# A change to a kernel

A Trainium2 kernel in Tile for eight cores. Each change is traced through the code before it is run; then its result is given, and at the end why.

## The inputs

From the reference program:

~~~python
D_MODEL = 1024
BATCH = 1
SEQ = 512
DEPTH = 2
SSM_GROUP = 16
N_GROUPS = D_MODEL // SSM_GROUP
SSM_STATE = 64
N_HEADS = 16
HEAD_DIM = D_MODEL // N_HEADS
ATTN_DIM = N_HEADS * HEAD_DIM
D_FF = 4 * D_MODEL
Q_BLOCK = 128
N_A_LAYERS = DEPTH // 2
N_B_LAYERS = DEPTH - N_A_LAYERS
RMS_EPS = 1e-6
DT_MIN = 1e-3
DT_MAX = 1e-1
kernel_name = "s5_fox_yoco_hybrid_trunk"
_drawn_inputs = setup_float32
def setup_float32(seed: int = 0) -> dict:
    key = jax.random.key(0)
    ks = jax.random.split(key, 20)
    f32 = jnp.float32
    def nrm(k, shape, scale):
        return scale * jax.random.normal(k, shape, f32)
    x = nrm(ks[0], (BATCH, SEQ, D_MODEL), 1.0)
    mix_norm = 1.0 + nrm(ks[1], (DEPTH, D_MODEL), 0.05)
    mlp_norm = 1.0 + nrm(ks[2], (DEPTH, D_MODEL), 0.05)
    mlp_w1 = nrm(ks[3], (DEPTH, D_MODEL, D_FF), D_MODEL ** -0.5)
    mlp_w2 = nrm(ks[4], (DEPTH, D_FF, D_MODEL), 0.5 * D_FF ** -0.5)
    ssm_log_dt = jax.random.uniform(ks[5], (N_A_LAYERS, N_GROUPS), f32,
                                    math.log(DT_MIN), math.log(DT_MAX))
    ssm_a_re = -0.5 + nrm(ks[6], (N_A_LAYERS, N_GROUPS, SSM_STATE), 0.01)
    ssm_a_im = math.pi * jnp.arange(SSM_STATE, dtype=f32) + nrm(ks[7], (N_A_LAYERS, N_GROUPS, SSM_STATE), 0.01)
    ssm_b_re = nrm(ks[8], (N_A_LAYERS, N_GROUPS, SSM_STATE, SSM_GROUP), (2 * SSM_GROUP) ** -0.5)
    ssm_b_im = nrm(ks[9], (N_A_LAYERS, N_GROUPS, SSM_STATE, SSM_GROUP), (2 * SSM_GROUP) ** -0.5)
    ssm_c_re = nrm(ks[10], (N_A_LAYERS, N_GROUPS, SSM_GROUP, SSM_STATE), (2 * SSM_STATE) ** -0.5)
    ssm_c_im = nrm(ks[11], (N_A_LAYERS, N_GROUPS, SSM_GROUP, SSM_STATE), (2 * SSM_STATE) ** -0.5)
    ssm_d = nrm(ks[12], (N_A_LAYERS, D_MODEL), 1.0)
    ssm_w_glu = nrm(ks[13], (N_A_LAYERS, D_MODEL, 2 * D_MODEL), D_MODEL ** -0.5)
    kv_norm = 1.0 + nrm(ks[14], (D_MODEL,), 0.05)
    w_kvf = nrm(ks[15], (D_MODEL, 2 * ATTN_DIM + N_HEADS), D_MODEL ** -0.5)
    b_f = jax.random.uniform(ks[16], (N_HEADS,), f32, 0.5, 3.0)
    attn_wq = nrm(ks[17], (N_B_LAYERS, D_MODEL, ATTN_DIM), D_MODEL ** -0.5)
    attn_wo = nrm(ks[18], (N_B_LAYERS, ATTN_DIM, D_MODEL), ATTN_DIM ** -0.5)
    final_norm = 1.0 + nrm(ks[19], (D_MODEL,), 0.05)
    return {"x": x, "mix_norm": mix_norm, "mlp_norm": mlp_norm, "mlp_w1": mlp_w1, "mlp_w2": mlp_w2,
            "ssm_log_dt": ssm_log_dt, "ssm_a_re": ssm_a_re, "ssm_a_im": ssm_a_im,
            "ssm_b_re": ssm_b_re, "ssm_b_im": ssm_b_im, "ssm_c_re": ssm_c_re, "ssm_c_im": ssm_c_im,
            "ssm_d": ssm_d, "ssm_w_glu": ssm_w_glu, "kv_norm": kv_norm, "w_kvf": w_kvf, "b_f": b_f,
            "attn_wq": attn_wq, "attn_wo": attn_wo, "final_norm": final_norm}
def setup_float32(seed=0):
    import zlib
    import numpy as np
    out = dict(_drawn_inputs(seed))
    spreads = {}
    factors = {'ssm_a_re': 8.0,
     'ssm_b_re': 3.267,
     'ssm_b_im': 3.243,
     'ssm_c_re': 3.226,
     'ssm_c_im': 3.295}
    for name, (base, spread) in spreads.items():
        noise = np.random.default_rng([zlib.crc32(name.encode()), seed]).standard_normal(out[name].shape)
        drawn = base * np.exp(spread * noise) if base else spread * noise
        out[name] = __import__('jax').numpy.asarray(drawn.astype(out[name].dtype))
    for name, factor in factors.items():
        out[name] = (out[name] * factor).astype(out[name].dtype)
    return out
def setup_inputs():
    return {k: jnp.asarray(v).astype(jnp.bfloat16) for k, v in setup_float32(0).items()}
~~~

## The kernel

This version passes the check below. Parts that the changes do not touch are left out, as marked.

~~~python
from concourse import mybir
import concourse.bass as bass
from concourse.masks import make_identity
G = [list(range(8))]
ALL = ("core_a", "core_b", "hbm")
BF = mybir.dt.bfloat16
F32 = mybir.dt.float32
ACT = mybir.ActivationFunctionType
ALU = mybir.AluOpType
AX = mybir.AxisListType
NB = 4
TB = 512 // NB
NQ = TB // 128
MAGIC = 12582912.0
TWO_PI = 6.28318
# ... lines 16 to 21 stand in the diff
        "mlp_norm": (None, ALL),
        "mlp_w1": (None, None, ALL),
        "mlp_w2": (None, ALL, None),
        "ssm_log_dt": (None, ALL),
        "ssm_a_re": (None, ALL, None),
# ... lines 27 to 36 left out
def bc(ap, shape):
    return ap.to_broadcast(shape)
# ... lines 39 to 42 left out
def body(tc, nc, ins, outs, sb, ps):
    s5c = tc.sbuf_pool(name="s5", bufs=1)
    s5 = s5c.__enter__()
    pe, ve, ac, po, sy = nc.tensor, nc.vector, nc.scalar, nc.gpsimd, nc.sync
    def mm(name="mm"):
        return ps.tile([128, 512], F32, name=name, tag="mm")
# ... lines 49 to 82 stand in the diff
    sy.dma_start(out=wg[:, :, 0:128], in_=glu[:, :, bass.ds(pid * 128, 128)])
    sy.dma_start(out=nrmo[:], in_=ins["mlp_norm"][:, :])
    sy.dma_start(out=nrm8[:, 0], in_=ins["mix_norm"][1].rearrange("(k p) -> k p", p=128))
    sy.dma_start(out=nrm8[:, 1], in_=ins["kv_norm"][:].rearrange("(k p) -> k p", p=128))
    w1 = [sb.tile([128, 8, 512], BF, name=f"w1_{l}") for l in range(2)]
    w2 = [sb.tile([128, 4, 1024], BF, name=f"w2_{l}") for l in range(2)]
    wq = sb.tile([128, 8, 128], BF, name="wq")
    wkk = sb.tile([128, 8, 128], BF, name="wkk")
    wv = sb.tile([128, 8, 130], BF, name="wv")
    wo = sb.tile([128, 8, 128], BF, name="wo")
    for l in range(2):
# ... lines 94 to 99 left out
        if l == 0:
# ... lines 101 to 106 left out
            sy.dma_start(out=bfb[:], in_=ins["b_f"][bass.ds(pid * 2, 2)].partition_broadcast(128))
            sy.dma_start(out=gfin[:], in_=ins["final_norm"][:].partition_broadcast(128))
    ident = sb.tile([128, 128], BF, name="ident")
    make_identity(nc, ident[:])
    kvec = s5.tile([128, 80], F32, name="kvec")
# ... lines 112 to 127 stand in the diff
    ve.memset(o16[:], 1.0 / 16)
    epst = sb.tile([128, 1], F32, name="epst")
# ... lines 130 to 141 stand in the diff
    ze, ue, he, oe, u3e, re0, re1 = (ex(n) for n in ("ze", "ue", "he", "oe", "u3e", "re0", "re1"))
    st = [[sb.tile([128, TB], BF, name=f"st{s}{b}") for b in range(NB)] for s in range(3)]
# ... lines 144 to 150 stand in the diff
            inc = cc.remote_dma_broadcast_einops(out[:], in_, remote_sem=sm_, repeat=pat)
            cc.wait_inc(sm_, inc, acquire=[out[:]])
        def a2a(out, in_, pat="R P S F -> S P R F"):
# ... lines 154 to 159 stand in the diff
        aa = s5.tile([128, 2, 8], F32, name="aa")
# ... lines 161 to 296 stand in the diff
        pe.transpose(pc[0:64, 128:256], Cg[:, 1], ident[:])
        pe.transpose(pc[64:128, 128:256], Cg[:, 0], ident[:])
        Ca = s5.tile([128, 8, 16], BF, name="Ca")
# ... lines 300 to 393 stand in the diff
        def W(shape, dt_, name, bufs=None):
            return wk.tile(shape, dt_, name=name, tag=name)
        def pers(shape, dt_, name):
            return [sb.tile(shape, dt_, name=f"{name}{b}") for b in range(NB)]
        h1, h2, h3 = (pers([128, TB], F32, n) for n in ("h1_", "h2_", "h3_"))
        h3b = pers([128, TB], BF, "h3b_")
# ... lines 400 to 408 stand in the diff
            ve.tensor_copy(t[:], p[0:16, 0:TB])
            gather(dst, t[:], "R p f -> S (R p) f")
        def stat_bc(dst):
            p = mm()
            pe.matmul(p[:, 0:TB], lhsT=o16[:], rhs=dst[:], start=True, stop=True)
# ... lines 414 to 418 left out
        def stage_g(b):
            p = mm()
            for c0 in (128, 0):
# ... lines 422 to 436 stand in the diff
                for k in range(8):
                    pe.matmul(p[:, f * 128:(f + 1) * 128], lhsT=w1[l][:, k, f * 128:(f + 1) * 128], rhs=ub[:, k], start=k == 0, stop=k == 7)
            rl = W([128, 4, TB], BF, "rl")
# ... lines 440 to 448 stand in the diff
                for di in range(4):
                    d = hf * 4 + di
                    for k in range(4):
                        pe.matmul(p[:, di * 128:(di + 1) * 128], lhsT=w2[0][:, k, d * 128:(d + 1) * 128], rhs=aT[:, k], start=k == 0, stop=k == 3)
                dst = pb[:, hf * 4:hf * 4 + 4].rearrange("p d t -> p (d t)")
                if hf:
                    ac.copy(dst, p[:])
# ... lines 456 to 461 stand in the diff
            ve.tensor_scalar(ms[:], pst[:, 0:TB], 1.0 / 1024, EPS, ALU.mult, ALU.add)
            r2 = W([128, TB], F32, "r2")
            ve.reciprocal(r2[:], ms[:])
            p = mm()
            for r in range(8):
                pe.matmul(p[:, 0:TB], lhsT=ident[:], rhs=re0[b][:, r], start=r == 0, stop=r == 7)
            t = W([128, TB], F32, "t")
            ve.tensor_tensor(t[:], p[:, 0:TB], r2[:], ALU.mult)
            ve.tensor_tensor(h2[b][:], t[:], h1[b][:], ALU.add)
# ... lines 471 to 477 stand in the diff
            ln = W([128, TB], F32, "ln")
            ac.activation(ln[:], pst[:, 0:TB], ACT.Ln, scale=1.0 / 1024, bias=epst[:])
            rb = W([128, TB], F32, "rb")
            ac.activation(rb[:], ln[:], ACT.Exp, scale=-0.5)
# ... lines 482 to 502 left out
            ac.activation(vv[:, b], p[:, 0:128], ACT.Copy, scale=rt[:])
            p = mm()
            for (w, c0) in ((wkk, 0), (wq, 128)):
                for k in range(8):
# ... lines 507 to 512 stand in the diff
                pe.matmul(o, lhsT=bc(hi[:, h:h + 1], [128, 128]), rhs=triu[:], start=True, stop=False)
                pe.matmul(o, lhsT=bc(lo[:, h:h + 1], [128, 128]), rhs=triu[:], start=False, stop=True)
            for h in range(2):
                dst = pF[:, h, b * 128:(b + 1) * 128]
# ... lines 517 to 524 left out
            for h in range(2):
                hs = slice(64 * h, 64 * h + 64)
                p = mm()
                pe.matmul(p[:, 0:n], lhsT=qT[b][hs], rhs=kT[hs, 0:n], start=True, stop=False)
                pe.matmul(p[:, n - 128:n], lhsT=ident[:], rhs=cmask[:], start=False, stop=True)
                sS = W([128, 512], F32, "sS")
                ve.tensor_tensor_reduce(sS[:, 0:n], p[:, 0:n], pF[:, h, 0:n], 1.0, 3e38, ALU.add, ALU.min, m[:, h:h + 1])
# ... lines 532 to 538 stand in the diff
                ve.reciprocal(rl_[:], l[:, h:h + 1])
                dgl = W([128, 128], BF, "dgl")
                ve.tensor_scalar(dgl[:], ident[:], rl_[:], None, ALU.mult)
                ptp = mm()
                for j in range(b + 1):
                    pe.matmul(ptp[:, j * 128:(j + 1) * 128], lhsT=pps[h][:, j * 128:(j + 1) * 128], rhs=dgl[:], start=True, stop=True)
                pts = W([128, 512], BF, "pts")
                if h:
# ... lines 547 to 557 stand in the diff
                pe.matmul(p[:, 0:TB], lhsT=wo[:, k], rhs=oe[b][:, k], start=k == 0, stop=k == 7)
            ve.tensor_tensor(h3[b][:], p[:, 0:TB], h2[b][:], ALU.add)
# ... lines 560 to 569 stand in the diff
            r2t = W([128, 1], F32, "r2t")
            ve.reciprocal(r2t[:], mt[:])
            pb = W([128, 8, TB], BF, "pb")
            for hf in range(2):
                p = mm()
                for k in range(4):
                    pe.matmul(p[:], lhsT=aT[:, k], rhs=w2[1][:, k, hf * 512:(hf + 1) * 512], start=k == 0, stop=k == 3)
                dst = pb[:, hf * 4:hf * 4 + 4].rearrange("p d t -> p (d t)")
                if hf:
                    ac.activation(dst, p[:], ACT.Copy, scale=r2t[:])
# ... lines 580 to 585 stand in the diff
                pe.matmul(p[:, 0:TB], lhsT=ident[:], rhs=re1[b][:, r], start=r == 0, stop=False)
            pe.matmul(p[:, 0:TB], lhsT=h3b[b][:], rhs=ident[:], start=False, stop=True)
# ... lines 588 to 590 left out
            ac.activation(junk[:], p[:, 0:TB], ACT.Square, accum_out=stc[:])
            ve.tensor_tensor(fb[:, 0:128], p[:, 0:TB], gfin[:], ALU.mult)
# ... lines 593 to 598 stand in the diff
            lf = W([128, 1], F32, "lf")
            ac.activation(lf[:], ssum[:], ACT.Ln, scale=1.0 / 1024, bias=epst[:])
            rf = W([128, 1], F32, "rf")
            ac.activation(rf[:], lf[:], ACT.Exp, scale=-0.5)
            ot = W([128, 8, 128], BF, "ot")
# ... lines 604 to 622 stand in the diff
~~~

## The check

Each version is built for the chip and then run in the instruction-level simulator with its race detector on. The run must end, and the outputs must be finite and agree with the reference within bounds. A version can fail by a data race, a semaphore race, a deadlock, NaN or inf, wrong values, a read of memory that it has not written, or a refusal by the build. The simulator fills memory that was never written with NaN and refuses most reads of bytes that still belong to an earlier tile. Tile gives a tile its slot at its first write; tiles of one tag take their slots in the order in which the code first writes them, while other ready work may be reordered; a deadlock over slots is found when the kernel is built.

## Change 1, to the kernel above

~~~diff
--- before.py
+++ after.py
@@ -16,6 +16,9 @@
 INV_2PI = 0.15915494309189535
 EPS = 1e-6
 NEG = -1e30
+XL = 2.3
+def PRIO(stage, b, started):
+    return (not started, stage, b)
 def input_shard_spec():
     return {
         "x": (None, None, ALL),
@@ -49,34 +52,31 @@
     def mmb(name="mmb"):
         return ps.tile([128, 1024], BF, name=name, tag="mm")
     LNEXP = "natural_log_exp_and_others"
-    ac.preload_act_table_set(LNEXP)
     xj = s5.tile([64, 8, 128], BF, name="xj")
     ab = s5.tile([8, 2, 2, 64], BF, name="ab")
     ldt = s5.tile([128, 8], BF, name="ldt")
     B1 = s5.tile([128, 8, 16], BF, name="B1")
-    B2 = s5.tile([128, 8, 16], BF, name="B2")
     gmb = s5.tile([128, 128], BF, name="gmb")
+    g8 = s5.tile([8, 16], BF, name="g8")
+    d8 = s5.tile([8, 16], BF, name="d8")
     Cg = s5.tile([128, 2, 64], BF, name="Cg")
-    dsk = s5.tile([64, 128], BF, name="dsk")
     nrm8 = s5.tile([8, 2, 128], BF, name="nrm8")
     nrmo = s5.tile([2, 128], BF, name="nrmo")
     gfin = sb.tile([128, 128], BF, name="gfin")
     bfb = sb.tile([128, 2], BF, name="bfb")
-    bre = ins["ssm_b_re"][0].rearrange("g p c -> p g c")
-    bim = ins["ssm_b_im"][0].rearrange("g p c -> p g c")
-    sy.dma_start(out=ldt[:], in_=ins["ssm_log_dt"][0].partition_broadcast(128))
-    sy.dma_start(out=ab[:, 0], in_=bc(ins["ssm_a_re"][0].unsqueeze(1), [8, 2, 64]))
-    sy.dma_start(out=ab[:, 1], in_=bc(ins["ssm_a_im"][0].unsqueeze(1), [8, 2, 64]))
-    sy.dma_start(out=xj[:], in_=ins["x"][0].rearrange("(j t) c -> j t c", t=8))
-    sy.dma_start(out=B1[0:64], in_=bre)
-    sy.dma_start(out=B1[64:128], in_=bim)
-    sy.dma_start(out=B2[0:64], in_=bim)
-    sy.dma_start(out=B2[64:128], in_=bre)
+    ac.dma_start(out=xj[:], in_=ins["x"][0].rearrange("(j t) c -> j t c", t=8))
+    ac.dma_start(out=ab[:, 0], in_=bc(ins["ssm_a_re"][0].unsqueeze(1), [8, 2, 64]))
+    ac.dma_start(out=ab[:, 1], in_=bc(ins["ssm_a_im"][0].unsqueeze(1), [8, 2, 64]))
+    ac.dma_start(out=ldt[:], in_=ins["ssm_log_dt"][0].partition_broadcast(128))
+    ac.preload_act_table_set(LNEXP)
     pid = nc.sync.partition_id()
+    sy.dma_start(out=B1[0:64], in_=ins["ssm_b_re"][0].rearrange("g p c -> p g c"))
+    sy.dma_start(out=B1[64:128], in_=ins["ssm_b_im"][0].rearrange("g p c -> p g c"))
     sy.dma_start(out=gmb[:], in_=ins["mix_norm"][0, bass.ds(pid * 128, 128)].partition_broadcast(128))
     sy.dma_start(out=Cg[:, 0], in_=ins["ssm_c_re"][0].rearrange("g c p -> (g c) p"))
     sy.dma_start(out=Cg[:, 1], in_=ins["ssm_c_im"][0].rearrange("g c p -> (g c) p"))
-    sy.dma_start(out=dsk[:], in_=ins["ssm_d"][0].partition_broadcast(64))
+    sy.dma_start(out=d8[:], in_=ins["ssm_d"][0].rearrange("(g c) -> g c", c=16))
+    sy.dma_start(out=g8[:], in_=ins["mix_norm"][0, bass.ds(pid * 128, 128)].rearrange("(g c) -> g c", c=16))
     wg = sb.tile([128, 8, 256], BF, name="wg")
     glu = ins["ssm_w_glu"][0].rearrange("(k p) f -> p k f", p=128)
     sy.dma_start(out=wg[:, :, 128:256], in_=glu[:, :, bass.ds(pid * 128 + 1024, 128)])
@@ -112,16 +112,17 @@
     po.iota(kvec[:, 0:8], pattern=[[-1, 8]], base=7, channel_multiplier=0, allow_small_or_imprecise_dtypes=True)
     po.iota(kvec[:, 8:16], pattern=[[1, 8]], base=1, channel_multiplier=0, allow_small_or_imprecise_dtypes=True)
     po.iota(kvec[:, 16:80], pattern=[[8, 64]], base=0, channel_multiplier=0, allow_small_or_imprecise_dtypes=True)
-    sgn = sb.tile([128, 1], F32, name="sgn")
+    sgn = s5.tile([128, 1], F32, name="sgn")
     ve.memset(sgn[0:64], 1.0)
     ve.memset(sgn[64:128], -1.0)
-    sg2 = sb.tile([128, 1], F32, name="sg2")
+    sg2 = s5.tile([128, 1], F32, name="sg2")
     ve.memset(sg2[0:64], -1.0)
     ve.memset(sg2[64:128], 1.0)
-    hpi = sb.tile([128, 1], F32, name="hpi")
+    tps = s5.tile([128, 1], F32, name="tps")
+    ve.memset(tps[0:64], TWO_PI)
+    ve.memset(tps[64:128], -TWO_PI)
+    hpi = s5.tile([128, 1], F32, name="hpi")
     ve.memset(hpi[:], 1.5707963)
-    magt = sb.tile([128, 1], F32, name="magt")
-    ve.memset(magt[:], MAGIC)
     ones = sb.tile([128, 128], BF, name="ones")
     ve.memset(ones[:], 1.0)
     o16 = sb.tile([128, 128], BF, name="o16")
@@ -130,12 +131,14 @@
     ve.memset(epst[:], EPS)
     P = s5.tile([128, 8, 15, 16], BF, name="P")
     po.memset(P[:, :, 8:15, :], 0.0)
-    triu = sb.tile([128, 128], BF, name="triu")
-    po.memset(triu[:], 1.0)
-    po.affine_select(out=triu[:], in_=triu[:], compare_op=ALU.is_ge, fill=0.0, base=0, pattern=[[1, 128]], channel_multiplier=-1)
-    cmask = sb.tile([128, 128], BF, name="cmask")
-    po.memset(cmask[:], 0.0)
-    po.affine_select(out=cmask[:], in_=cmask[:], compare_op=ALU.is_ge, fill=-NEG, base=0, pattern=[[-1, 128]], channel_multiplier=1)
+    S3 = [128, 8, 64]
+    sc = s5.tile(S3, BF, name="sc")
+    ss = s5.tile(S3, BF, name="ss")
+    ve.memset(sc[:, :, 0:1], 0.0)
+    ve.memset(ss[:, :, 0:1], 0.0)
+    perm = s5.tile([128, 128], BF, name="perm")
+    ve.tensor_copy(perm[:, 0:64], ident[:, 64:128])
+    ve.tensor_copy(perm[:, 64:128], ident[:, 0:64])
     def ex(name):
         return [sb.tile([128, 8, TB], BF, name=f"{name}{b}") for b in range(NB)]
     sme = sb.tile([64, 8, 8], F32, name="sme")
@@ -144,7 +147,9 @@
     FW = 130
     fe = [sb.tile([128, 8, FW], BF, name=f"fe{b}") for b in range(NB)]
     every = [sme] + ze + ue + he + oe + u3e + re0 + re1 + fe + st[0] + st[1] + st[2]
-    with tc.collective(replica_groups=G, shared_outs=[t[:] for t in every], sems=len(every)) as cc:
+    ET = mybir.EngineType
+    with tc.collective(replica_groups=G, shared_outs=[t[:] for t in every], sems=len(every)) as cc, \
+            tc.manual_schedule(engines={ET.PE, ET.Activation, ET.DVE, ET.Pool}):
         semi = iter(cc.sems)
         def gather(out, in_, pat="R p f -> S p R f"):
             sm_ = next(semi)
@@ -154,6 +159,16 @@
             sm_ = next(semi)
             inc = cc.remote_dma_broadcast_einops(out[:], in_, remote_sem=sm_, rearrange=pat)
             cc.wait_inc(sm_, inc, acquire=[out[:]])
+        S4 = [128, 8, 8, 16]
+        S5D = [128, 8, 8, 8, 2]
+        SP2 = [128, 8, 8, 2]
+        def outer(eng, out, E2, X):
+            eng.tensor_tensor(out.rearrange("p g t (c two) -> p g t c two", two=2),
+                              bc(E2[:].unsqueeze(3), S5D),
+                              bc(X[:].rearrange("p g (c two) -> p g c two", two=2).unsqueeze(2), S5D), ALU.mult)
+        px = mmb()
+        for t in range(8):
+            pe.transpose(px[:, t * 64:(t + 1) * 64], xj[:, t], ident[0:64, 0:64])
         pa = mmb()
         pe.transpose(pa[:, 0:8], ab[:, 0].rearrange("g a p -> g (a p)"), ident[0:8, 0:8])
         pe.transpose(pa[:, 8:16], ab[:, 1].rearrange("g a p -> g (a p)"), ident[0:8, 0:8])
@@ -161,136 +176,71 @@
         ve.tensor_copy(aa[:], pa[:, 0:16].rearrange("p (a g) -> p a g", a=2))
         are, aim = aa[:, 0], aa[:, 1]
         dt = s5.tile([128, 8], F32, name="dt")
+        xsq = s5.tile([128, 512], BF, name="xsq")
         ac.activation(dt[:], ldt[:], ACT.Exp)
+        ac.activation(xsq[:], px[:, 0:512], ACT.Square)
+        ad = s5.tile([128, 8], F32, name="ad")
+        ve.tensor_tensor(ad[:], are, dt[:], ALU.mult)
         th = s5.tile([128, 8], F32, name="th")
         ve.scalar_tensor_tensor(th[:], aim, INV_2PI, dt[:], ALU.mult, ALU.mult)
-        thm = s5.tile([128, 8], F32, name="thm")
-        ve.tensor_scalar(thm[:], th[:], MAGIC, None, ALU.add)
-        thf = s5.tile([128, 8], F32, name="thf")
-        ve.scalar_tensor_tensor(thf[:], thm[:], MAGIC, th[:], ALU.subtract, ALU.subtract)
-        ad = s5.tile([128, 8], F32, name="ad")
-        ve.tensor_tensor(ad[:], are, dt[:], ALU.mult)
         exk = s5.tile([128, 8, 16], F32, name="exk")
         ve.tensor_tensor(exk[:], bc(ad[:].unsqueeze(2), [128, 8, 16]), bc(kvec[:, 0:16].unsqueeze(1), [128, 8, 16]), ALU.mult)
         Em = s5.tile([128, 8, 16], F32, name="Em")
         ac.activation(Em[:], exk[:], ACT.Exp)
         ac.preload_act_table_set("trig_and_small")
-        def phases(name, c0, c1, act_add):
-            n = c1 - c0
-            S = [128, 8, n]
-            tau, tM, fr, fa, sn, cs = (s5.tile(S, F32, name=f"{name}{i}") for i in range(6))
-            ve.tensor_tensor(tau[:], bc(thf[:].unsqueeze(2), S), bc(kvec[:, c0:c1].unsqueeze(1), S), ALU.mult)
-            if act_add:
-                ac.activation(tM[:], tau[:], ACT.Identity, bias=magt[:])
-            else:
-                ve.tensor_scalar(tM[:], tau[:], MAGIC, None, ALU.add)
-            ve.scalar_tensor_tensor(fr[:], tM[:], MAGIC, tau[:], ALU.subtract, ALU.subtract)
-            ac.activation(sn[:], fr[:], ACT.Sin, scale=TWO_PI)
-            ac.activation(fa[:], fr[:], ACT.Abs)
-            ac.activation(cs[:], fa[:], ACT.Sin, bias=hpi[:], scale=-TWO_PI)
-            return sn, cs
-        snk, csk = phases("pk", 0, 16, False)
-        SP2 = [128, 8, 8, 2]
+        thm = s5.tile([128, 8], F32, name="thm")
+        ve.tensor_scalar(thm[:], th[:], MAGIC, None, ALU.add)
+        thf = s5.tile([128, 8], F32, name="thf")
+        ve.scalar_tensor_tensor(thf[:], thm[:], MAGIC, th[:], ALU.subtract, ALU.subtract)
+        pss = mm()
+        for t in range(8):
+            pe.matmul(pss[0:64, t:t + 1], lhsT=xsq[:, t * 64:(t + 1) * 64], rhs=ones[:, 0:1], start=True, stop=True)
+        pB = mm()
+        pe.matmul(pB[:, 0:128], lhsT=perm[:], rhs=B1[:].rearrange("p g c -> p (g c)"), start=True, stop=True)
+        def phases(name, eng, c0, c1):
+            S = [128, 8, c1 - c0]
+            tau, tM, fr = (s5.tile(S, F32, name=f"{name}{i}") for i in range(3))
+            eng.tensor_tensor(tau[:], bc(thf[:].unsqueeze(2), S), bc(kvec[:, c0:c1].unsqueeze(1), S), ALU.mult)
+            eng.tensor_scalar(tM[:], tau[:], MAGIC, MAGIC, ALU.add, ALU.subtract)
+            eng.tensor_tensor(fr[:], tM[:], tau[:], ALU.subtract)
+            return fr
+        frk = phases("pk", ve, 0, 16)
+        xss = s5.tile([64, 8], F32, name="xss")
+        ve.tensor_copy(xss[:], pss[0:64, 0:8])
+        gather(sme, xss[:])
+        frc = phases("pc", po, 16, 80)
+        SK = [128, 8, 16]
+        snk, fak, csk = (s5.tile(SK, F32, name=f"sk{i}") for i in range(3))
+        ac.activation(snk[:], frk[:], ACT.Sin, scale=TWO_PI)
+        ac.activation(fak[:], frk[:], ACT.Abs)
+        ac.activation(csk[:], fak[:], ACT.Sin, bias=hpi[:], scale=-TWO_PI)
+        gv = gmb[:].rearrange("p (g c) -> p g c", g=8)
+        B1g = s5.tile([128, 8, 16], BF, name="B1g")
+        B2g = s5.tile([128, 8, 16], BF, name="B2g")
+        ve.scalar_tensor_tensor(B2g[:], pB[:, 0:128].rearrange("p (g c) -> p g c", g=8), sg2[:], gv, ALU.mult, ALU.mult)
+        ve.tensor_tensor(B1g[:], B1[:], gv, ALU.mult)
+        sm = s5.tile([128, 8, 8], F32, name="sm")
+        def s(i):
+            return sm[:, i]
+        den = s5.tile([128, 2, 8], F32, name="den")
+        ve.tensor_tensor(den[:], aa[:], aa[:], ALU.mult)
         ErP, EiP, ErV, EiV = (s5.tile(SP2, BF, name=f"E2_{i}") for i in range(4))
         E1 = s5.tile([128, 2, 8], F32, name="E1")
         def pairs(dst, tab, k0):
             ve.tensor_tensor(dst[:], bc(Em[:, :, k0:k0 + 8].unsqueeze(3), SP2), bc(tab[:, :, k0:k0 + 8].unsqueeze(3), SP2), ALU.mult)
-        S4 = [128, 8, 8, 16]
-        S5D = [128, 8, 8, 8, 2]
-        def outer(eng, out, E2, X):
-            eng.tensor_tensor(out.rearrange("p g t (c two) -> p g t c two", two=2),
-                              bc(E2[:].unsqueeze(3), S5D),
-                              bc(X[:].rearrange("p g (c two) -> p g c two", two=2).unsqueeze(2), S5D), ALU.mult)
-        px = mmb()
-        for t in range(8):
-            pe.transpose(px[:, t * 64:(t + 1) * 64], xj[:, t], ident[0:64, 0:64])
-        xsq = s5.tile([128, 512], BF, name="xsq")
-        ac.activation(xsq[:], px[:, 0:512], ACT.Square)
-        pss = mm()
-        for t in range(8):
-            pe.matmul(pss[0:64, t:t + 1], lhsT=xsq[:, t * 64:(t + 1) * 64], rhs=ones[:, 0:1], start=True, stop=True)
-        xss = s5.tile([64, 8], F32, name="xss")
-        ve.tensor_copy(xss[:], pss[0:64, 0:8])
-        gather(sme, xss[:])
-        xT = sb.tile([128, 64, 8], BF, name="xT")
-        ac.copy(xT[:].rearrange("c j t -> c t j"), px[:, 0:512].rearrange("c (t j) -> c t j", t=8))
-        gv = bc(gmb[:].rearrange("p (g c) -> p g c", g=8), [128, 8, 16])
-        B1g = s5.tile([128, 8, 16], BF, name="B1g")
-        B2g = s5.tile([128, 8, 16], BF, name="B2g")
-        ve.tensor_tensor(B1g[:], B1[:], gv, ALU.mult)
-        ve.scalar_tensor_tensor(B2g[:], B2[:], sg2[:], gv, ALU.mult, ALU.mult)
+        pt1 = s5.tile(S4, BF, name="pt1")
+        pt2 = s5.tile(S4, BF, name="pt2")
+        ve.tensor_tensor(s(0), den[:, 0], den[:, 1], ALU.add)
         pairs(EiP, snk, 0)
+        ve.reciprocal(s(1), s(0))
+        outer(ve, pt2[:], EiP, B2g)
         pairs(ErP, csk, 0)
         ve.tensor_tensor(E1[:, 0], Em[:, :, 8], csk[:, :, 8], ALU.mult)
         ve.tensor_tensor(E1[:, 1], Em[:, :, 8], snk[:, :, 8], ALU.mult)
-        pt1 = s5.tile(S4, BF, name="pt1")
-        pt2 = s5.tile(S4, BF, name="pt2")
-        outer(ve, pt2[:], EiP, B2g)
         outer(ve, pt1[:], ErP, B1g)
         ve.tensor_tensor(P[:, :, 0:8, :], pt1[:], pt2[:], ALU.add)
-        pw = mmb()
-        for g in range(8):
-            pe.transpose(pw[:, g * 128:(g + 1) * 128], P[:, g, 0:8, :].rearrange("p a c -> p (a c)"), ident[:])
-        Wa = s5.tile([128, 8, 128], BF, name="Wa")
-        Wb = s5.tile([128, 8, 128], BF, name="Wb")
-        pwv = pw[:].rearrange("p (g f) -> p g f", g=8)
-        ve.tensor_copy(Wa[:], pwv)
-        ac.copy(Wb[:, :, 0:64], pwv[:, :, 64:128])
-        ac.mul(Wb[:, :, 64:128], pwv[:, :, 0:64], -1.0)
-        xms = s5.tile([64, 8], F32, name="xms")
-        ve.tensor_reduce(xms[:], sme[:].rearrange("p r t -> p t r"), axis=AX.X, op=ALU.add)
-        xv = s5.tile([64, 8], F32, name="xv")
-        ve.tensor_scalar(xv[:], xms[:], 1.0 / 1024, EPS, ALU.mult, ALU.add)
-        I32 = mybir.dt.int32
-        ih = s5.tile([64, 8], I32, name="ih")
-        ve.tensor_scalar(ih[:], xv[:].bitcast(I32), 1, None, ALU.arith_shift_right)
-        ig = s5.tile([64, 8], I32, name="ig")
-        ve.tensor_scalar(ig[:], ih[:], -1.0, float(0x5F3759DF), ALU.mult, ALU.add)
-        y = ig[:].bitcast(F32)
-        for it in range(3):
-            a = s5.tile([64, 8], F32, name=f"nwa{it}")
-            b_ = s5.tile([64, 8], F32, name=f"nwb{it}")
-            yn = s5.tile([64, 8], F32, name=f"nwy{it}")
-            ve.tensor_tensor(a[:], y, y, ALU.mult)
-            ve.scalar_tensor_tensor(b_[:], a[:], -0.5, xv[:], ALU.mult, ALU.mult)
-            ve.scalar_tensor_tensor(yn[:], b_[:], 1.5, y, ALU.add, ALU.mult)
-            y = yn[:]
-        xr = y
-        X4 = [64, 8, 8, 16]
-        xh = s5.tile(X4, BF, name="xh")
-        xv4 = xj[:].rearrange("j t (g c) -> j g t c", g=8)
-        pu = mmb()
-        U = s5.tile([128, 8, 64], BF, name="U")
-        for hf in range(2):
-            gs = slice(hf * 4, hf * 4 + 4)
-            X4h = [64, 4, 8, 16]
-            ve.tensor_tensor(xh[:, gs], xv4[:, gs], bc(xr.unsqueeze(1).unsqueeze(3), X4h), ALU.mult)
-            for g in range(hf * 4, hf * 4 + 4):
-                pe.transpose(pu[:, g * 64:(g + 1) * 64], xh[:, g].rearrange("j t c -> j (t c)"), ident[0:64, 0:64])
-        ac.copy(U[:], pu[:, 0:512].rearrange("p (g j) -> p g j", g=8))
-        snc, csc = phases("pc", 16, 80, True)
-        CT, ST = csc[:], snc[:]
-        r8 = s5.tile([128, 8, 64], F32, name="r8")
-        po.tensor_copy(r8[:], bc(Em[:, :, 15:16], [128, 8, 64]))
-        po.memset(r8[:, :, 0:1], 0.0)
-        sm = s5.tile([128, 8, 8], F32, name="sm")
-        def s(i):
-            return sm[:, i]
         e1r, e1i = E1[:, 0], E1[:, 1]
-        den = s5.tile([128, 2, 8], F32, name="den")
-        ve.tensor_tensor(den[:], aa[:], aa[:], ALU.mult)
-        ve.tensor_tensor(s(0), den[:, 0], den[:, 1], ALU.add)
-        ve.reciprocal(s(1), s(0))
         fph = s5.tile([128, 2, 8], F32, name="fph")
-        ve.scalar_tensor_tensor(s(2), e1r, -1.0, are, ALU.add, ALU.mult)
-        ve.tensor_tensor(s(3), e1i, aim, ALU.mult)
-        ve.scalar_tensor_tensor(s(4), e1r, -1.0, aim, ALU.add, ALU.mult)
-        ve.tensor_tensor(s(5), e1i, are, ALU.mult)
-        ve.tensor_tensor(s(6), s(2), s(3), ALU.add)
-        ve.tensor_tensor(s(7), s(5), s(4), ALU.subtract)
-        ve.tensor_tensor(fph[:], sm[:, 6:8], bc(sm[:, 1:2], [128, 2, 8]), ALU.mult)
-        pr = bc(fph[:, 0].unsqueeze(2), [128, 8, 16])
-        pi = bc(fph[:, 1].unsqueeze(2), [128, 8, 16])
         pc = mmb()
         pe.transpose(pc[0:64, 0:128], Cg[:, 0], ident[:])
         pe.transpose(pc[64:128, 0:128], Cg[:, 1], ident[:])
@@ -300,94 +250,162 @@
         Cb = s5.tile([128, 8, 16], BF, name="Cb")
         ac.activation(Ca[:], pc[:, 0:128].rearrange("p (g c) -> p g c", g=8), ACT.Copy, scale=sgn[:])
         ac.activation(Cb[:], pc[:, 128:256].rearrange("p (g c) -> p g c", g=8), ACT.Copy, scale=-1.0)
+        dg8 = s5.tile([8, 8, 16], BF, name="dg8")
+        po.tensor_tensor(dg8[:], bc(d8[:].unsqueeze(1), [8, 8, 16]), bc(g8[:].unsqueeze(1), [8, 8, 16]), ALU.mult)
+        pe.transpose(pa[:, 16:24], dg8[:].rearrange("g t c -> g (t c)"), ident[0:8, 0:8])
+        dcol = s5.tile([128, 8], BF, name="dcol")
+        ac.copy(dcol[:], pa[:, 16:24])
+        Dd = s5.tile([128, 8, 128], BF, name="Dd")
+        po.tensor_tensor(Dd[:], bc(ident[:].unsqueeze(1), [128, 8, 128]), bc(dcol[:].unsqueeze(2), [128, 8, 128]), ALU.mult)
+        pw = mmb()
+        for g in range(8):
+            pe.transpose(pw[:, g * 128:(g + 1) * 128], P[:, g, 0:8, :].rearrange("p a c -> p (a c)"), ident[:])
+        Wa = s5.tile([128, 8, 128], BF, name="Wa")
+        pwv = pw[:].rearrange("p (g f) -> p g f", g=8)
+        xT = sb.tile([128, 64, 8], BF, name="xT")
+        CT, ST, SU = (s5.tile(S3, BF, name=n) for n in ("CT", "ST", "SU"))
+        fac = s5.tile(S3, F32, name="fac")
+        r8 = s5.tile(S3, F32, name="r8")
+        ac.copy(r8[:], bc(Em[:, :, 15:16], S3))
+        ac.activation(fac[:], frc[:], ACT.Abs)
+        ac.activation(CT[:], fac[:], ACT.Sin, bias=hpi[:], scale=-TWO_PI)
+        ac.copy(Wa[:, 4:8], pwv[:, 4:8])
+        ac.activation(SU[:], frc[:], ACT.Sin, scale=tps[:])
+        ac.activation(ST[:], frc[:], ACT.Sin, scale=TWO_PI)
+        xms = s5.tile([64, 8], F32, name="xms")
+        xv = s5.tile([64, 8], F32, name="xv")
+        I32 = mybir.dt.int32
+        ih = s5.tile([64, 8], I32, name="ih")
+        ig = s5.tile([64, 8], I32, name="ig")
+        pr = bc(fph[:, 0].unsqueeze(2), [128, 8, 16])
+        pi = bc(fph[:, 1].unsqueeze(2), [128, 8, 16])
         C1 = s5.tile([128, 8, 16], BF, name="C1")
         C2 = s5.tile([128, 8, 16], BF, name="C2")
         cq = s5.tile([128, 4, 8, 16], F32, name="cq")
-        ve.tensor_tensor(cq[:, 0], Ca[:], pr, ALU.mult)
-        ve.tensor_tensor(cq[:, 1], Cb[:], pi, ALU.mult)
-        ve.tensor_tensor(C1[:], cq[:, 0], cq[:, 1], ALU.add)
-        ve.tensor_tensor(cq[:, 2], Cb[:], pr, ALU.mult)
-        ve.tensor_tensor(cq[:, 3], Ca[:], pi, ALU.mult)
-        ve.tensor_tensor(C2[:], cq[:, 2], cq[:, 3], ALU.subtract)
+        def newton():
+            yield ve.tensor_reduce(xms[:], sme[:].rearrange("p r t -> p t r"), axis=AX.X, op=ALU.add)
+            yield ve.tensor_scalar(xv[:], xms[:], 1.0 / 1024, EPS, ALU.mult, ALU.add)
+            yield ve.tensor_scalar(ih[:], xv[:].bitcast(I32), 1, None, ALU.arith_shift_right)
+            yield ve.tensor_scalar(ig[:], ih[:], -1.0, float(0x5F3759DF), ALU.mult, ALU.add)
+            y = ig[:].bitcast(F32)
+            for it in range(3):
+                a, b_, yn = (s5.tile([64, 8], F32, name=f"nw{n}{it}") for n in "aby")
+                yield ve.tensor_tensor(a[:], y, y, ALU.mult)
+                yield ve.scalar_tensor_tensor(b_[:], a[:], -0.5, xv[:], ALU.mult, ALU.mult)
+                yield ve.scalar_tensor_tensor(yn[:], b_[:], 1.5, y, ALU.add, ALU.mult)
+                y = yn[:]
+            newton.y = y
+        def cphi():
+            yield ve.scalar_tensor_tensor(s(2), e1r, -1.0, are, ALU.add, ALU.mult)
+            yield ve.tensor_tensor(s(3), e1i, aim, ALU.mult)
+            yield ve.scalar_tensor_tensor(s(4), e1r, -1.0, aim, ALU.add, ALU.mult)
+            yield ve.tensor_tensor(s(5), e1i, are, ALU.mult)
+            yield ve.tensor_tensor(s(6), s(2), s(3), ALU.add)
+            yield ve.tensor_tensor(s(7), s(5), s(4), ALU.subtract)
+            yield ve.tensor_tensor(fph[:], sm[:, 6:8], bc(sm[:, 1:2], [128, 2, 8]), ALU.mult)
+            yield ve.tensor_tensor(cq[:, 0], Ca[:], pr, ALU.mult)
+            yield ve.tensor_tensor(cq[:, 1], Cb[:], pi, ALU.mult)
+            yield ve.tensor_tensor(C1[:], cq[:, 0], cq[:, 1], ALU.add)
+            yield ve.tensor_tensor(cq[:, 2], Cb[:], pr, ALU.mult)
+            yield ve.tensor_tensor(cq[:, 3], Ca[:], pi, ALU.mult)
+            yield ve.tensor_tensor(C2[:], cq[:, 2], cq[:, 3], ALU.subtract)
+        ng, cg = newton(), cphi()
+        live = [cg, ng]
+        while live:
+            for it_ in list(live):
+                if next(it_, None) is None:
+                    live.remove(it_)
+        xr = newton.y
+        ve.tensor_copy(Wa[:, 0:4], pwv[:, 0:4])
+        pairs(ErV, csk, 8)
+        pairs(EiV, snk, 8)
+        vt = [s5.tile(S4, BF, name=f"vt{i}") for i in range(4)]
+        outer(po, vt[0][:], ErV, C1)
+        outer(po, vt[1][:], EiV, C2)
+        xh = s5.tile([64, 8, 8, 16], BF, name="xh")
+        xv4 = xj[:].rearrange("j t (g c) -> j g t c", g=8)
+        pu = mmb()
+        U = s5.tile([128, 8, 64], BF, name="U")
         MT = s5.tile([128, 8, 128], BF, name="MT")
-        for half in range(2):
-            pm = mm()
-            for gi in range(4):
-                g = half * 4 + gi
-                for t in range(8):
-                    pe.matmul(pm[:, gi * 128 + t * 16: gi * 128 + t * 16 + 16],
-                              lhsT=P[:, g, 7 - t:15 - t, :].rearrange("p a c -> p (a c)"),
-                              rhs=C1[:, g], start=True, stop=True)
-            ac.copy(MT[:, half * 4:half * 4 + 4].rearrange("p g f -> p (g f)"), pm[:])
+        pms = [mm(), mm()]
+        def toeplitz(g):
+            pm, c0 = pms[g // 4], g % 4 * 128
+            pe.matmul(pm[:, c0:c0 + 128], lhsT=ident[:], rhs=Dd[:, g], start=True, stop=False)
+            for t in range(8):
+                pe.matmul(pm[:, c0 + t * 16:c0 + t * 16 + 16], lhsT=P[:, g, 7 - t:15 - t, :].rearrange("p a c -> p (a c)"),
+                          rhs=C1[:, g], start=False, stop=t == 7)
+        for hf in range(2):
+            gs = slice(hf * 4, hf * 4 + 4)
+            ve.tensor_tensor(xh[:, gs], xv4[:, gs], bc(xr.unsqueeze(1).unsqueeze(3), [64, 4, 8, 16]), ALU.mult)
+        Vc = s5.tile(S4, BF, name="Vc")
+        Vs = s5.tile(S4, BF, name="Vs")
         pv, pvb = mm(), mm()
+        for hf in range(2):
+            for g in range(hf * 4, hf * 4 + 4):
+                pe.transpose(pu[:, g * 64:(g + 1) * 64], xh[:, g].rearrange("j t c -> j (t c)"), ident[0:64, 0:64])
+            ac.copy(U[:, hf * 4:hf * 4 + 4], pu[:, hf * 256:hf * 256 + 256].rearrange("p (g j) -> p g j", g=4))
         for g in range(8):
             pe.matmul(pv[:, g * 64:(g + 1) * 64], lhsT=Wa[:, g], rhs=U[:, g], start=True, stop=True)
         for g in range(8):
-            pe.matmul(pvb[:, g * 64:(g + 1) * 64], lhsT=Wb[:, g], rhs=U[:, g], start=True, stop=True)
-        S3 = [128, 8, 64]
-        z1 = s5.tile(S3, BF, name="z1")
-        z2 = s5.tile(S3, BF, name="z2")
-        zin = s5.tile(S3, BF, name="zin")
-        zz = s5.tile(S3, F32, name="zz")
-        ve.tensor_tensor(z1[:], pv[:].rearrange("p (g j) -> p g j", g=8), CT, ALU.mult)
-        ve.tensor_tensor(z2[:], pvb[:].rearrange("p (g j) -> p g j", g=8), ST, ALU.mult)
+            pe.matmul(pvb[0:64, g * 64:(g + 1) * 64], lhsT=Wa[:, g, 64:128], rhs=U[:, g], start=True, stop=True)
+            pe.matmul(pvb[64:128, g * 64:(g + 1) * 64], lhsT=Wa[:, g, 0:64], rhs=U[:, g], start=True, stop=True)
+        outer(ve, vt[2][:], ErV, C2)
+        outer(ve, vt[3][:], EiV, C1)
+        z1, z2, zin, zz = (s5.tile(S3, BF, name=n) for n in ("z1", "z2", "zin", "zz"))
+        ve.memset(r8[:, :, 0:1], 0.0)
+        ve.tensor_tensor(z1[:], pv[:].rearrange("p (g j) -> p g j", g=8), CT[:], ALU.mult)
+        ve.tensor_tensor(z2[:], pvb[:].rearrange("p (g j) -> p g j", g=8), SU[:], ALU.mult)
         ve.tensor_tensor(zin[:], z1[:], z2[:], ALU.add)
         fl = "p g j -> p (g j)"
         ve.tensor_tensor_scan(zz[:].rearrange(fl), r8[:].rearrange(fl), zin[:].rearrange(fl), 0.0, ALU.mult, ALU.add)
-        sc = s5.tile(S3, BF, name="sc")
-        ss = s5.tile(S3, BF, name="ss")
-        ve.memset(sc[:, :, 0:1], 0.0)
-        ve.memset(ss[:, :, 0:1], 0.0)
-        for hf in range(2):
-            gs = slice(hf * 4, hf * 4 + 4)
-            ve.tensor_tensor(sc[:, gs, 1:64], zz[:, gs, 0:63], CT[:, gs, 0:63], ALU.mult)
-            ve.tensor_tensor(ss[:, gs, 1:64], zz[:, gs, 0:63], ST[:, gs, 0:63], ALU.mult)
-        pairs(ErV, csk, 8)
-        pairs(EiV, snk, 8)
-        Vc = s5.tile(S4, BF, name="Vc")
-        Vs = s5.tile(S4, BF, name="Vs")
-        vt = [s5.tile(S4, BF, name=f"vt{i}") for i in range(4)]
-        outer(po, vt[0][:], ErV, C1)
-        outer(po, vt[1][:], EiV, C2)
+        for g in range(8):
+            toeplitz(g)
+            if g % 4 == 3:
+                ac.copy(MT[:, g - 3:g + 1].rearrange("p g f -> p (g f)"), pms[g // 4][:])
+        ve.tensor_tensor(sc[:, :, 1:64], zz[:, :, 0:63], CT[:, :, 0:63], ALU.mult)
+        ve.tensor_tensor(ss[:, :, 1:64], zz[:, :, 0:63], ST[:, :, 0:63], ALU.mult)
+        ve.tensor_tensor(Vs[:], vt[2][:], vt[3][:], ALU.subtract)
         ve.tensor_tensor(Vc[:], vt[0][:], vt[1][:], ALU.add)
-        outer(ve, vt[2][:], ErV, C2)
-        outer(ve, vt[3][:], EiV, C1)
-        ve.tensor_tensor(Vs[:], vt[2][:], vt[3][:], ALU.subtract)
-        dg = s5.tile([64, 128], BF, name="dg")
-        ve.tensor_tensor(dg[:], dsk[:], gmb[0:64], ALU.mult)
-        xdg = s5.tile([64, 8, 128], BF, name="xdg")
-        po.tensor_tensor(xdg[:].rearrange("j t (g c) -> j g t c", g=8), xh[:], bc(dg[:].rearrange("j (g c) -> j g c", g=8).unsqueeze(2), X4), ALU.mult)
+        ac.copy(xT[:].rearrange("c j t -> c t j"), px[:, 0:512].rearrange("c (t j) -> c t j", t=8))
+        ac.preload_act_table_set("gelu_apprx_tanh_and_others")
         ys = s5.tile([64, 8, 128], BF, name="ys")
-        for half in range(2):
-            py = mm()
-            for gi in range(4):
-                g = half * 4 + gi
-                o = py[0:64, gi * 128:(gi + 1) * 128]
-                pe.matmul(o, lhsT=U[:, g], rhs=MT[:, g], start=True, stop=False)
-                pe.matmul(o, lhsT=sc[:, g], rhs=Vc[:, g].rearrange("p t c -> p (t c)"), start=False, stop=False)
-                pe.matmul(o, lhsT=ss[:, g], rhs=Vs[:, g].rearrange("p t c -> p (t c)"), start=False, stop=True)
-            dst = ys[:, :, half * 64:half * 64 + 64].rearrange("j t (g c) -> j g t c", g=4)
-            src = py[0:64].rearrange("j (g t c) -> j g t c", g=4, t=8)
-            if half == 0:
-                ac.copy(dst, src)
-            else:
-                ve.tensor_copy(dst, src)
-        pz = mm()
+        pys = [mm(), mm()]
+        for g in range(8):
+            o = pys[g // 4][0:64, g % 4 * 128:g % 4 * 128 + 128]
+            pe.matmul(o, lhsT=U[:, g], rhs=MT[:, g], start=True, stop=False)
+            pe.matmul(o, lhsT=sc[:, g], rhs=Vc[:, g].rearrange("p t c -> p (t c)"), start=False, stop=False)
+            pe.matmul(o, lhsT=ss[:, g], rhs=Vs[:, g].rearrange("p t c -> p (t c)"), start=False, stop=True)
+            if g % 4 == 3:
+                half = g // 4
+                dst = ys[:, :, half * 64:half * 64 + 64].rearrange("j t (g c) -> j g t c", g=4)
+                src = pys[half][0:64].rearrange("j (g t c) -> j g t c", g=4, t=8)
+                if half == 0:
+                    ac.copy(dst, src)
+                else:
+                    ve.tensor_copy(dst, src)
+        pz = mmb()
         for t in range(8):
-            o = pz[:, t * 64:(t + 1) * 64]
-            pe.matmul(o, lhsT=xdg[:, t], rhs=ident[0:64, 0:64], start=True, stop=False)
-            pe.matmul(o, lhsT=ys[:, t], rhs=ident[0:64, 0:64], start=False, stop=True)
+            pe.transpose(pz[:, t * 64:(t + 1) * 64], ys[:, t], ident[0:64, 0:64])
         JB = 64 // NB
         for b in range(NB):
             zb = sb.tile([128, JB, 8], BF, name=f"zb{b}")
-            ac.activation(zb[:].rearrange("c j t -> c t j"), pz[:].rearrange("c (t j) -> c t j", t=8)[:, :, b * JB:(b + 1) * JB], ACT.Gelu_apprx_tanh)
+            ac.activation(zb[:].rearrange("c j t -> c t j"), pz[:, 0:512].rearrange("c (t j) -> c t j", t=8)[:, :, b * JB:(b + 1) * JB], ACT.Gelu_apprx_tanh)
             gather(ze[b], zb[:].rearrange("c j t -> c (j t)"))
         pn = mmb()
         pe.transpose(pn[:, 0:2], nrmo[:], ident[0:2, 0:2])
         pe.transpose(pn[:, 2:10], nrm8[:, 0], ident[0:8, 0:8])
         pe.transpose(pn[:, 10:18], nrm8[:, 1], ident[0:8, 0:8])
-        gcol = sb.tile([128, 18], F32, name="gcol")
-        ve.tensor_copy(gcol[:], pn[:, 0:18])
+        gcol = sb.tile([128, 2], F32, name="gcol")
+        ve.tensor_copy(gcol[:], pn[:, 0:2])
+        gp = sb.tile([128, 2, 8, 2], BF, name="gp")
+        ve.tensor_scalar(gp[:, 0], bc(pn[:, 2:10].unsqueeze(2), [128, 8, 2]), -0.125, None, ALU.mult)
+        ve.tensor_copy(gp[:, 1], bc(pn[:, 10:18].unsqueeze(2), [128, 8, 2]))
+        triu = sb.tile([128, 128], BF, name="triu")
+        po.memset(triu[:], 1.0)
+        po.affine_select(out=triu[:], in_=triu[:], compare_op=ALU.is_ge, fill=0.0, base=0, pattern=[[1, 128]], channel_multiplier=-1)
+        cmask = sb.tile([128, 128], BF, name="cmask")
+        po.memset(cmask[:], 0.0)
+        po.affine_select(out=cmask[:], in_=cmask[:], compare_op=ALU.is_ge, fill=-NEG, base=0, pattern=[[-1, 128]], channel_multiplier=1)
         s5c.__exit__(None, None, None)
         wkc = tc.tile_pool(name="wk", bufs=3, reuse_waits="tile")
         wk = wkc.__enter__()
@@ -400,9 +418,11 @@
         qT, kT = pers([128, TB], BF, "qT"), sb.tile([128, 512], BF, name="kT")
         vv = sb.tile([128, 4, 128], BF, name="vv")
         pF = sb.tile([128, 2, 512], F32, name="pF")
-        def source_stat(h, dst):
+        def source_sq(h):
             sq = W([128, TB], BF, "sq")
             ac.activation(sq[:], h[:], ACT.Square)
+            return sq
+        def source_stat(sq, dst):
             p = mm()
             pe.matmul(p[0:16, 0:TB], lhsT=ones[:, 0:16], rhs=sq[:], start=True, stop=True)
             t = W([16, TB], BF, "srcst")
@@ -422,15 +442,17 @@
                 for k in range(8):
                     pe.matmul(p[:, c0:c0 + 128], lhsT=wg[:, k, c0:c0 + 128], rhs=ze[b][:, k], start=k == 0, stop=k == 7)
             tg = W([128, TB], F32, "tg")
-            tanh = ac.activation(tg[:], p[:, 128:256], ACT.Tanh, scale=0.5)
+            ac.activation(tg[:], p[:, 128:256], ACT.Tanh, scale=0.5)
             tv = W([128, TB], F32, "tv")
             ve.scalar_tensor_tensor(tv[:], tg[:], 1.0, p[:, 0:128], ALU.add, ALU.mult)
             ve.scalar_tensor_tensor(h1[b][:], tv[:], 0.5, xT[:].rearrange("c j t -> c (j t)")[:, b * TB:(b + 1) * TB], ALU.mult, ALU.add)
             u1 = W([128, TB], BF, "u1")
             ve.tensor_scalar(u1[:], h1[b][:], gcol[:, 0:1], None, ALU.mult)
             gather(ue[b], u1[:])
-            source_stat(h1[b], st[0][b])
-            return tanh
+            sq = source_sq(h1[b])
+            yield 0.95, 1.4
+            source_stat(sq, st[0][b])
+            yield 0.1, XL
         def mlp_in(l, ub):
             p = mm()
             for f in range(4):
@@ -440,9 +462,10 @@
             ac.activation(rl[:].rearrange("p f t -> p (f t)"), p[:], ACT.Relu)
             aT = W([128, 4, TB], BF, "aT")
             ve.tensor_tensor(aT[:], rl[:], rl[:], ALU.mult)
+            yield 1.9, 1.1
             return aT
         def stage_m(b):
-            aT = mlp_in(0, ue[b])
+            aT = yield from mlp_in(0, ue[b])
             pb = W([128, 8, TB], BF, "pb")
             for hf in range(2):
                 p = mm()
@@ -456,6 +479,7 @@
                 else:
                     ve.tensor_copy(dst, p[:])
             a2a(re0[b], pb[:])
+            yield 1.9, 0.8 + XL
         def stage_h(b):
             pst = stat_bc(st[0][b])
             ms = W([128, TB], F32, "ms")
@@ -471,7 +495,10 @@
             h2b = W([128, TB], BF, "h2b")
             ve.tensor_copy(h2b[:], h2[b][:])
             gather(he[b], h2b[:])
-            source_stat(h2[b], st[1][b])
+            sq = source_sq(h2[b])
+            yield 0.55, 1.2
+            source_stat(sq, st[1][b])
+            yield 0.1, XL
         def stage_q(b):
             pst = stat_bc(st[1][b])
             pst2 = stat_tok(st[1][b])
@@ -507,6 +534,7 @@
                     pe.matmul(p[:, c0:c0 + 128], lhsT=w[:, k], rhs=he[b][:, k], start=k == 0, stop=k == 7)
             ve.tensor_tensor(kT[:, b * TB:(b + 1) * TB], p[:, 0:128], rb[:], ALU.mult)
             ve.tensor_tensor(qT[b][:], p[:, 128:256], rb[:], ALU.mult)
+            yield 1.6, 1.6
             pf = mm()
             for h in range(2):
                 o = pf[:, h * 128:(h + 1) * 128]
@@ -532,7 +560,9 @@
                 pp = W([128, 512], BF, "pp")
                 ac.activation(pp[:, 0:n], sS[:, 0:n], ACT.Exp, bias=m[:, h:h + 1], scale=-1.0, accum_out=l[:, h:h + 1])
                 pps.append(pp)
+            yield 0.4 + 0.1 * b, 1.6 + 0.3 * b
             po_ = mm()
+            ptss = []
             for h in range(2):
                 hs = slice(64 * h, 64 * h + 64)
                 rl_ = W([128, 1], F32, f"rl_{h}")
@@ -547,11 +577,17 @@
                     ac.copy(pts[:, 0:n], ptp[:, 0:n])
                 else:
                     ve.tensor_copy(pts[:, 0:n], ptp[:, 0:n])
+                ptss.append(pts)
+            yield 0.12 * (b + 1), 0.5 + 0.1 * b
+            for h in range(2):
+                hs = slice(64 * h, 64 * h + 64)
+                pts = ptss[h]
                 for j in range(b + 1):
                     pe.matmul(po_[hs, 0:128], lhsT=vv[:, j, hs], rhs=pts[:, j * 128:(j + 1) * 128], start=j == 0, stop=j == b)
             ob = W([128, TB], BF, "ob")
             ve.tensor_copy(ob[:], po_[:, 0:128])
             gather(oe[b], ob[:])
+            yield 0.12 * (b + 1), 0.3 + XL
         def stage_w(b):
             p = mm()
             for k in range(8):
@@ -560,10 +596,13 @@
             u3 = W([128, TB], BF, "u3")
             ve.tensor_scalar(u3[:], h3[b][:], gcol[:, 1:2], None, ALU.mult)
             gather(u3e[b], u3[:])
-            source_stat(h3[b], st[2][b])
+            sq = source_sq(h3[b])
             ac.copy(h3b[b][:], h3[b][:])
+            yield 0.5, 0.9
+            source_stat(sq, st[2][b])
+            yield 0.1, XL
         def stage_n(b):
-            aT = mlp_in(1, u3e[b])
+            aT = yield from mlp_in(1, u3e[b])
             pst2 = stat_tok(st[2][b])
             mt = W([128, 1], F32, "mt")
             ve.tensor_scalar(mt[:], pst2[:, 0:1], 1.0 / 1024, EPS, ALU.mult, ALU.add)
@@ -580,6 +619,7 @@
                 else:
                     ve.tensor_scalar(dst, p[:], r2t[:], None, ALU.mult)
             a2a(re1[b], pb[:])
+            yield 1.9, 0.8 + XL
         def stage_f(b):
             p = mm()
             for r in range(8):
@@ -593,6 +633,7 @@
             ve.tensor_copy(fb[:, 128:129], stc[:])
             ve.tensor_tensor(fb[:, 129:130], stc[:], fb[:, 128:129], ALU.subtract)
             gather(fe[b], fb[:])
+            yield 0.55, 1.2 + XL
         def stage_o(b):
             ssum = W([128, 1], F32, "ssum")
             ve.tensor_reduce(ssum[:], fe[b][:, :, 128:130], axis=AX.XY, op=ALU.add)
@@ -604,19 +645,56 @@
             ve.tensor_scalar(ot[:], fe[b][:, :, 0:128], rf[:], None, ALU.mult)
             r0 = b * TB
             sy.dma_start(out=outs[0][0, r0:r0 + 128, :], in_=ot[:].rearrange("p r f -> p (r f)"))
-        for b in range(NB):
-            tanh = stage_g(b)
-        load = ac.preload_act_table_set(LNEXP)
-        tc.add_manual_dep(load.ins, tanh.ins.name, mybir.DependencyInfo(mybir.DependencyClass.NoSync, mybir.DependencyReason.DATA), reason="table order")
-        qsc = sb.tile([128, 8], F32, name="qsc")
-        ve.tensor_scalar(qsc[:], gcol[:, 2:10], -0.125, None, ALU.mult)
-        G_, M_, H_, Q_, W_, N_, F_, O_ = stage_g, stage_m, stage_h, stage_q, stage_w, stage_n, stage_f, stage_o
-        M_(0)
-        for k in range(8):
-            ve.tensor_scalar(wq[:, k], wq[:, k], qsc[:, k:k + 1], None, ALU.mult)
-            ve.tensor_scalar(wkk[:, k], wkk[:, k], gcol[:, 10 + k:11 + k], None, ALU.mult)
-            ve.tensor_scalar(wv[:, k], wv[:, k], gcol[:, 10 + k:11 + k], None, ALU.mult)
-        for f, b in ((M_, 1), (H_, 0), (M_, 2), (Q_, 0), (H_, 1), (M_, 3), (W_, 0), (Q_, 1), (H_, 2), (N_, 0), (W_, 1), (Q_, 2), (H_, 3),
-                     (N_, 1), (F_, 0), (W_, 2), (Q_, 3), (N_, 2), (F_, 1), (O_, 0), (W_, 3), (F_, 2), (O_, 1), (N_, 3), (O_, 2), (F_, 3), (O_, 3)):
-            f(b)
+            yield 0.0, 0.0
+        def stage_x(b):
+            ac.preload_act_table_set(LNEXP)
+            for w, i in ((wv, 1), (wkk, 1), (wq, 0)):
+                n = w.shape[2] // 2
+                v = w[:].rearrange("p k (f two) -> p k f two", two=2)
+                ve.tensor_tensor(v, v, bc(gp[:, i].unsqueeze(2), [128, 8, n, 2]), ALU.mult)
+            yield 0.0, 2.0
+        stages = dict(G=stage_g, M=stage_m, X=stage_x, H=stage_h, Q=stage_q, W=stage_w, N=stage_n, F=stage_f, O=stage_o)
+        before = dict(G="", M="G", X="", H="M", Q="H", W="Q", N="W", F="N", O="F")
+        rank = {k: i for i, k in enumerate(stages)}
+        todo, end, run = [], {}, {}
+        for k in stages:
+            for b in range(NB):
+                if k != "X" or b == 0:
+                    todo.append((k, b))
+        now = 0.0
+        def ready(t):
+            k, b = t
+            if t in run:
+                return run[t][1]
+            need = [(d, b) for d in before[k]]
+            if k == "Q":
+                need.append(("X", 0))
+                if b:
+                    need.append(("Q", b - 1))
+            if k == "X":
+                need = [("G", NB - 1)]
+            if any(n not in end for n in need):
+                return None
+            if k == "G":
+                return 0.8 * b
+            return max(end[n] for n in need)
+        while todo:
+            cand = [(ready(t), t) for t in todo]
+            cand = [c for c in cand if c[0] is not None]
+            first = min(c[0] for c in cand)
+            if first > now:
+                now = first
+            avail = [c for c in cand if c[0] <= now + 0.05]
+            r_, t = min(avail, key=lambda c: PRIO(rank[c[1][0]], c[1][1], c[1] in run))
+            if t not in run:
+                run[t] = [stages[t[0]](t[1]), 0.0]
+            step = next(run[t][0], None)
+            if step is None:
+                end[t] = run[t][1]
+                todo.remove(t)
+            else:
+                now += step[0]
+                run[t][1] = now + step[1]
+                if t[0] == "Q" and False:
+                    pass
         wkc.__exit__(None, None, None)
~~~

### Trace

1. The hunks, in order.
 - Header: `XL`, `PRIO`, build-time Python only.
 - Loads: `xj`, `ab`, `ldt` move to the ACT queue; `B2` and `dsk` go; `g8`, `d8` [8,16] come.
 - Constants: `sgn`, `sg2`, `hpi` move to `s5`; `tps`, `perm` are new; `magt` goes; `sc`, `ss` are allocated early; `triu`, `cmask` move later.
 - `tc.manual_schedule` over PE, ACT, DVE, Pool.
 - SSM set-up: reordered; `pB`, `dg8`, `dcol`, `Dd`, `SU` are new; `Wb`, `xdg` go; `zz`, `CT`, `ST` become BF.
 - Output: `pz` becomes bf16 transposes; `gcol` shrinks to 2 columns; `gp` is new.
 - Stages become generators with yields; a list scheduler replaces the fixed order; `stage_x` scales the weights.

2. `pe.matmul(pB[:, 0:128], lhsT=perm[:], rhs=B1...)`. perm columns 0:64 are ident columns 64:128, so output row m<64 is B1 row m+64, the imaginary part, and rows 64:128 are the real part. That is the old `B2`. `B2g` reads `pB` as its only PSUM input, on DVE, so it is legal.

3. Does the new phase arithmetic keep its rounding? `tM` is now `(tau+MAGIC)-MAGIC` in one `tensor_scalar`; the Trainium skill gives the Vector engine fp32 compute internally, and the old form also subtracted MAGIC inside an instruction. Largest tau is about 0.5*504 = 252, far below MAGIC. Pool runs this for the `pc` table on SBUF operands only. `fr = tM - tau` has the old sign.

4. Sign of the removed `Wb`. It was [Wa cols 64:128, -Wa cols 0:64]. Now `pvb[0:64]` uses `Wa[:, g, 64:128]`, `pvb[64:128]` uses `Wa[:, g, 0:64]` unsigned, and `SU` has scale `tps` = +TWO_PI below, -TWO_PI above. z2 is unchanged. The two outputs lie in different quadrants, so a `start` in one does not clear the other's bits.

5. The skip term. `dg8[g,t,c] = d[g,c]*gamma[g,c]`; its transpose is [128 (t c), 8] in `pa[:, 16:24]`, copied to SBUF by ACT as `dcol`. Pool forms `Dd` = ident times `dcol`, all in SBUF. In `toeplitz(g)` the first matmul, `start=True`, writes 128 columns; the eight 16-column matmuls have `start=False` and add, since all 128 columns have their bits set. For g=0, 1, 3 in one bank: the `start` of g=1 clears the bits of the whole bank but not the data, after g=0 has finished adding; matmuls complete in program order. Row a, column t hits P index 7-t+a, which is 7 at a=t, so the diagonal sits at equal times. U is `xh` without gamma, so the product is old `xdg`. Only t=7 carries `stop`; on trn2 last_mm has no effect by the PSUM page of the Trainium skill.

6. Can PSUM slots deadlock under a fixed engine order? `px` now lives until `ac.copy(xT...)`, after the MT copies. First writes run px, pa, pss, pB, pc, pw, pu, pv, pvb, then the two `pms`. `pss`, `pB`, `pa`, `pc` have their last readers earlier in program order. When `pvb` is written px and pv remain; slots come from a free pool, so px does not block. With `pms` the live set is px, pv, pvb and two more, within eight banks; the pool's `bufs` line is not printed.

7. The interleaved DVE helpers. `live = [cg, ng]` and `next(it_, None) is None` drops a generator early if an instruction builder returned None. The old text used `tanh.ins` and `load.ins`, so ACT builders return objects; the DVE builders' return is not shown. If they return objects, 13 steps each run, `newton.y` is set before exhaustion, and `cphi` reads `Ca`, `Cb`, `E1`, `s(1)`, all written above.

8. Scan and its operands. `r8` is copied by ACT from Em index 15 (k=8), then `ve.memset(r8[:, :, 0:1], 0.0)` before the scan, so groups reset. `zz` is now BF: is the carry kept in fp32? Compute is fp32 internally; the output rounding is like that of `sc`, which was already BF. Whether a builder check objects to a BF scan output cannot be read here. `sc`, `ss` column 0 is memset early; columns 1:64 follow.

9. Moved names. `sgn`, `sg2`, `hpi` are read only before `s5c.__exit__`; `triu`, `cmask`, `gp`, `gcol`, `xT` are in `sb`. `gcol[:, 0:1]` and `[:, 1:2]` remain covered; the old columns 2:18 are replaced by `gp`. `gp[:, 0]` holds -0.125*norm, exact in BF; for wv n=65, so 130 columns are scaled, each weight once. s5 shrinks by `Wb`, `xdg`, `B2` and several F32 tables against a few BF additions.

10. Scheduler dependence. G3 starts after G0 to G2, so X's need of ("G", 3) puts LNEXP behind every Tanh. Q needs X, H of its block and the preceding Q, so scaled weights and kT columns exist. H reads `st[0][b]` after M, M after G's end. F needs N and O needs F, so every shared buffer is read after its gather is written in program order.

11. Do yields keep more than three `wk` tiles of a tag alive? Tag `sq`: G0 runs 0 to 0.95 (resume 2.35), G1 to 1.9, G2 to 2.85; then started G0 wins by PRIO and reads its `sq` before G3 writes a fourth. Three live, three slots.

12. Later trips. M0 starts near 5.3, M1 at 7.2, M0 resumes at 9.1: two `aT` live. M work ends near 20.5, X follows, then H0 20.5-21.05 (resume 22.25), H1 to 21.6, H2 from about 21.7 to 22.25, when H0 resumes; H3 waits for M3 near 23.6. Again at most three `sq`. Only one Q is open, so two `pp` and two `pts`; `po_` is first written after the last yield. N also holds `aT`, with 1.9 of work against 1.1 of delay, so at most two. No PSUM tile has been written and left unread across a yield in the printed lines.

13. Gelu path. `pe.transpose(pz[:, t*64:...], ys[:, t], ident[0:64, 0:64])` writes bf16 into a bf16 tile with even, contiguous runs; MT already holds the skip term. The ACT table order is gelu, Tanh, then LNEXP.

14. Weighing. No certain fault appears. Remaining risks are the BF scan output, unseen pool sizes and the unseen return value of DVE builders. The riskiest new access is the fourth `sq` write in the interleaved stages, closed by `PRIO`'s `not started` preference, which resumes the oldest holder first. The forecast is a pass.

Verdict before the run: it passes the check (chance of passing: 77 in 100).

### Result

The version passed the check.

## Why change 1 passed

A near version was refused by the build:

~~~text
ValueError: I-308: Engine Pool is invalid for TensorScalarPtr instruction. Must be DVE. A scalar_tensor_tensor runs only on the Vector engine (DVE), and the compiler refuses the program. Use nc.vector.scalar_tensor_tensor
~~~

From that version to this one:

~~~diff
--- before.py
+++ after.py
@@ -202,6 +202,6 @@
             tau, tM, fr = (s5.tile(S, F32, name=f"{name}{i}") for i in range(3))
             eng.tensor_tensor(tau[:], bc(thf[:].unsqueeze(2), S), bc(kvec[:, c0:c1].unsqueeze(1), S), ALU.mult)
-            eng.tensor_scalar(tM[:], tau[:], MAGIC, None, ALU.add)
-            eng.scalar_tensor_tensor(fr[:], tM[:], MAGIC, tau[:], ALU.subtract, ALU.subtract)
+            eng.tensor_scalar(tM[:], tau[:], MAGIC, MAGIC, ALU.add, ALU.subtract)
+            eng.tensor_tensor(fr[:], tM[:], tau[:], ALU.subtract)
             return fr
         frk = phases("pk", ve, 0, 16)
~~~

The place most easily broken is the phase helper that now takes its engine as an argument: `frc = phases("pc", po, 16, 80)` runs the 64-column table on Pool, while `frk` runs on DVE. The near version formed `fr` with `eng.scalar_tensor_tensor(...)`. With `eng` equal to `po`, that is the instruction which the message refuses: "Engine Pool is invalid for TensorScalarPtr instruction. Must be DVE". The rule comes from the message.

Here the subtraction of MAGIC moves into `eng.tensor_scalar(tM[:], tau[:], MAGIC, MAGIC, ALU.add, ALU.subtract)`, and `eng.tensor_tensor(fr[:], tM[:], tau[:], ALU.subtract)` finishes the work. Both forms were accepted on Pool. The value is the same rounding residue, (tau+MAGIC)-MAGIC-tau, provided that the sum is rounded to fp32 between the two operations; the passing values agree with that. All Pool operands here are SBUF tiles, which the Trainium skill's PSUM page requires.

In the unchanged kernel the three-operand form stood on `ve`, so no engine rule was touched. The remaining `scalar_tensor_tensor` lines printed are all on `ve`.

On a chip. No chip run of this version is shown, and a pass in the simulator leaves that open.

The trace in hindsight. The forecast was right. Step 3 met the deciding lines but judged mainly rounding and memory; it did not ask which instruction forms Pool accepts, and quoted fp32 compute for the Vector engine although `pc` runs on Pool. Step 5 holds in "U is `xh` without gamma, so the product is old `xdg`": `Dd` is diagonal, so U as `lhsT` against it gives the entries of `xdg`, with j again on the partitions, and they are now summed into `pys` in place of the `xdg` matmul into `pz`. Step 9 holds in "-0.125*norm, exact in BF", because the norm is bf16 and 0.125 is a power of two. Step 12 is false in "`po_` is first written after the last yield": `yield 0.12 * (b + 1), 0.3 + XL` still follows that write. `ob` reads `po_` before that yield, so the conclusion that no PSUM tile waits unread across a yield stands. Steps 6, 7 and 14 rested on an unseen PSUM `bufs` and DVE return values. The pass settles the builder's acceptance of the BF scan output, the slots, and that the interleaved helpers yield usable objects.

To carry over. When a helper gains an engine argument and is called with Pool, check each instruction form in it against what Pool accepts: here `scalar_tensor_tensor` is DVE only, while `tensor_scalar` and `tensor_tensor` on SBUF build.
